# A change to a kernel

A Trainium2 kernel in raw Bass. Each change is traced through the code before it is run; then its result is given, and at the end why.

## The inputs

From the reference program:

~~~python
D_MODEL = 1024
BATCH = 1
SEQ = 1024
DEPTH = 1
MEM_LEN = 256
LN_EPS = 1e-5
DN_ALPHA = (2.0 * DEPTH) ** 0.25
DN_BETA = (8.0 * DEPTH) ** -0.25
DIL_GROUPS = ((128, 1), (512, 4), (2048, 16))
N_DIL_GROUPS = 3
DIL_HEADS = 4
DIL_HEAD_DIM = 128
DIL_WIDTH = DIL_HEADS * DIL_HEAD_DIM
DIL_GROUP_COLS = N_DIL_GROUPS * DIL_HEADS * DIL_HEAD_DIM
DIL_QKV_COLS = 3 * DIL_GROUP_COLS
DIL_BLOCK = 128
REL_BUCKETS = 32
REL_MAX_DIST = 2048
HG_HEADS = 4
HG_DK = 128
HG_DV = 128
HG_WIDTH = HG_HEADS * HG_DV
HG_COLS = 4 * HG_WIDTH
HG_I_OFF = DIL_QKV_COLS + HG_WIDTH
HG_CHUNK = 64
MEM_HEADS = 4
MEM_HEAD_DIM = 128
MEM_WIDTH = MEM_HEADS * MEM_HEAD_DIM
N_BRANCHES = 3
GATE_COLS = N_BRANCHES * D_MODEL
IN_COLS = DIL_QKV_COLS + HG_COLS + MEM_WIDTH + GATE_COLS
IN_SPLITS = (DIL_QKV_COLS, DIL_QKV_COLS + HG_COLS, DIL_QKV_COLS + HG_COLS + MEM_WIDTH)
PEER_HEADS = 8
PEER_N_KEYS = 128
PEER_N_EXPERTS = PEER_N_KEYS * PEER_N_KEYS
PEER_DHALF = 128
PEER_DKEY = 2 * PEER_DHALF
def setup_inputs(seed: int = 0) -> dict:
    key = jax.random.key(seed)
    ks = jax.random.split(key, 18)
    f32 = jnp.float32
    def nrm(k, shape, scale):
        return jax.random.normal(k, shape, f32) * scale
    col_scale = np.ones((IN_COLS,), np.float32)
    col_scale[2 * DIL_GROUP_COLS:3 * DIL_GROUP_COLS] = DN_BETA
    col_scale[HG_I_OFF:HG_I_OFF + HG_WIDTH] = DN_BETA
    mem_scale = np.concatenate([np.ones((MEM_WIDTH,)), np.full((MEM_WIDTH,), DN_BETA)]).astype(np.float32)
    d_inv = D_MODEL ** -0.5
    return {
        'x': nrm(ks[0], (BATCH, SEQ, D_MODEL), 1.0),
        'mem': nrm(ks[1], (BATCH, MEM_LEN, D_MODEL), 1.0),
        'w_in': nrm(ks[2], (DEPTH, D_MODEL, IN_COLS), d_inv) * jnp.asarray(col_scale),
        'b_gate': nrm(ks[3], (DEPTH, GATE_COLS), 0.1),
        'w_mem_kv': nrm(ks[4], (DEPTH, D_MODEL, 2 * MEM_WIDTH), d_inv) * jnp.asarray(mem_scale),
        'rel_bias': nrm(ks[5], (REL_BUCKETS, N_DIL_GROUPS * DIL_HEADS), 0.3),
        'hgrn_lb': nrm(ks[6], (DEPTH + 1, HG_HEADS * HG_DK), 0.1),
        'hgrn_norm_w': 1.0 + nrm(ks[7], (DEPTH, HG_WIDTH), 0.05),
        'w_branch': nrm(ks[8], (DEPTH, N_BRANCHES, DIL_WIDTH, D_MODEL), DIL_WIDTH ** -0.5 * DN_BETA),
        'w_out': nrm(ks[9], (DEPTH, D_MODEL, D_MODEL), d_inv * DN_BETA),
        'ln1_g': 1.0 + nrm(ks[10], (DEPTH, D_MODEL), 0.05),
        'ln1_b': nrm(ks[11], (DEPTH, D_MODEL), 0.02),
        'w_peer_q': nrm(ks[12], (DEPTH, D_MODEL, PEER_HEADS * PEER_DKEY), d_inv),
        'peer_sub_keys': nrm(ks[13], (DEPTH, PEER_HEADS, 2, PEER_N_KEYS, PEER_DHALF), PEER_DHALF ** -0.5),
        'peer_u': nrm(ks[14], (DEPTH, PEER_N_EXPERTS, D_MODEL), d_inv),
        'peer_v': nrm(ks[15], (DEPTH, PEER_N_EXPERTS, D_MODEL), DN_BETA),
        'ln2_g': 1.0 + nrm(ks[16], (DEPTH, D_MODEL), 0.05),
        'ln2_b': nrm(ks[17], (DEPTH, D_MODEL), 0.02),
    }
def setup_inputs(seed=0):
    import zlib
    import numpy as np
    out = dict(_drawn_inputs(seed))
    spreads = {}
    factors = {'b_gate': 3.343, 'rel_bias': 3.58, 'hgrn_norm_w': 3.003, 'ln2_b': 2.881}
    for name, (base, spread) in spreads.items():
        noise = np.random.default_rng([zlib.crc32(name.encode()), seed]).standard_normal(out[name].shape)
        drawn = base * np.exp(spread * noise) if base else spread * noise
        out[name] = __import__('jax').numpy.asarray(drawn.astype(out[name].dtype))
    for name, factor in factors.items():
        out[name] = (out[name] * factor).astype(out[name].dtype)
    return out
~~~

## The kernel

This version passes the check below. Parts that the changes do not touch are left out, as marked.

~~~python
import math
from contextlib import ExitStack
import numpy as np
import concourse.bass as bass
from concourse import mybir
F32 = mybir.dt.float32
F32R = mybir.dt.float32r
U32 = mybir.dt.uint32
ALU = mybir.AluOpType
ACT = mybir.ActivationFunctionType
AX = mybir.AxisListType.X
P = 128
S = 1024
D = 1024
KD = D // P
HALF = 512
NHALF = S // HALF
NB = HALF // P
NH = 4
# ... lines 20 to 22 left out
CH = 64
NCH = HALF // CH
PH = 8
# ... lines 26 to 37 left out
TOK = 4
# ... lines 39 to 47 left out
E_ROWS = 4
E_GROUPS = SLOTS // E_ROWS
E_MID, E_OUT, E_PQ = 8, 8, 8
G_OUT = E_MID * (D // P) // E_ROWS
G_PQ = G_OUT + E_OUT * (D // P // 2) // E_ROWS
C_Q, C_K, C_V = 0, G * NH * P, 2 * G * NH * P
C_HG = 3 * G * NH * P
C_MQ = C_HG + 4 * NH * P
C_GATE = C_MQ + NH * P
HEAD_TILES = [("f", C_HG), ("i", C_HG + 512), ("hq", C_HG + 1024), ("g", C_HG + 1536), ("mq", C_MQ)]
for _g in range(G):
# ... lines 59 to 64 stand in the diff
NT = T_PQ + 2 * PH
LATER = NT // 2 - T_MID // 2
def bucket_constants():
    exact = BUCKETS // 2
    onehot = np.zeros((BUCKETS, G, 384), np.float32)
    mask = np.zeros((NH, G, 384), np.float32)
    for g, dil in enumerate(DIL):
# ... lines 72 to 79 left out
def shape_constants():
    onehot, mask = bucket_constants()
    s, c = np.arange(P)[:, None], np.arange(P)[None, :]
    causal = ((s <= c) & (s // CH == c // CH)).astype(np.uint32)
    resets = (np.arange(HALF) % CH != 0).astype(np.float32)
    return {
# ... lines 86 to 88 left out
        "c_causal": np.tile(causal, (1, NB)),
# ... lines 90 to 94 left out
class Steps:
    def __init__(self, sem, names, seed=1):
        self.sem = sem
        self.seed = seed
        self.names = names
        self.n = len(names)
        self.at = {name: i + 1 for i, name in enumerate(names)}
        assert len(self.at) == self.n, "two steps of one name"
        self.emitted = 0
    def after(self, name, it):
        return (it + self.seed) * self.n + self.at[name]
    def mark(self, name):
        assert self.names[self.emitted % self.n] == name, (self.names[self.emitted % self.n], name)
        self.emitted += 1
        return self.sem, 1
# ... lines 110 to 114 left out
        self.before = {}
# ... lines 116 to 123 left out
DVE_HEAD = """fa key gm scan d1 inat qe ke d2 kl scm qa vt0 s0 s1 s2 s3 s4 s5 s6 s7 s8
# ... lines 125 to 127 left out
ACT_HEAD = """f i hq sg mq ln e1 e1n k0 e2 e3 kln q0 vn0 k1 x0_0 x0_1 x0_2 x0_3 ln0 xm_0 xm_1 xm_2 xm_3
# ... lines 129 to 143 left out
def layer(nc, A):
    x_d, out_d = A["x"], A["out"]
    w_in = A["w_in"].rearrange("l (k p) c -> p (l k) c", p=P)
    w_br = A["w_branch"].rearrange("l b (k p) c -> p (l b) k c", p=P)
    w_out = A["w_out"].rearrange("l (k p) c -> p (l k) c", p=P)
    w_pq = A["w_peer_q"].rearrange("l (k p) c -> p (l k) c", p=P)
# ... lines 150 to 167 left out
    with ctx:
        def sem(name):
            return ctx.enter_context(nc.semaphore(name))
        base = (nc.sbuf_base + 31) // 32 * 32
        top = [base, base]
        where = {}
        def at(name, shape, dt=F32, offset=None):
            size = (int(np.prod(shape[1:])) * 4 + 31) // 32 * 32
            if offset is None:
                offset = top[0]
# ... lines 178 to 188 left out
        causal = at("causal", [P, HALF], U32)
        resets = at("resets", [P, HALF])
        cols = at("cols", [P, 36])
        lbc = at("lbc", [P, 32])
        zero1 = at("zero1", [P, 1])
        state = at("state", [P, NH, P])
        km = at("km", [P, NH, MEM])
        vm = at("vm", [P, 2, NH * P])
        w_raw = [at(f"w_raw{i}", [P, KD, P]) for i in range(2)]
        w_hi = [at(f"w_hi{i}", [P, KD, P], F32R) for i in range(2)]
        w_lo = [at(f"w_lo{i}", [P, KD, P], F32R) for i in range(2)]
        x_hi = at("x_hi", [P, KD, HALF], F32R)
        x_lo = at("x_lo", [P, KD, HALF], F32R)
# ... lines 202 to 230 left out
        r_side = top[0]
# ... lines 232 to 238 left out
        o_hi = at("o_hi", [P, 3 * NH, HALF], F32R, offset=r_head)
        o_lo = at("o_lo", [P, 3 * NH, HALF], F32R)
        m_hi = at("m_hi", [P, KD, HALF], F32R)
        m_lo = at("m_lo", [P, KD, HALF], F32R)
        sgate = at("sgate", [P, 3, HALF])
        assert top[0] <= r_side
        macc = at("macc", [P, 2, HALF], offset=r_br)
# ... lines 246 to 248 left out
        r_top = top[0]
# ... lines 250 to 284 left out
        sk_n = at("sk_n", [P, 2 * PH, P])
        sk_t = at("sk_t", [P, 2 * PH, P])
        mem_n = at("mem_n", [P, 2, D])
        mem_t = at("mem_t", [P, KD, MEM])
        wkv = at("wkv", [P, KD, HALF])
        wvv = over("wvv", "x_hi", [P, KD, HALF])
        x_n = [at("x_n0", [P, NB, D], offset=r_side), at("x_n1", [P, NB, D], offset=r_top)]
        table = at("table", [P, ROWS, P], offset=r_c)
        u_ring = at("u_ring", [P, U_ROWS, D])
        score_in = at("score_in", [P, 2, 4, P])
        v_ring = at("v_ring", [P, V_TILES, D])
        h1 = at("h1", [P, D])
        res2 = at("res2", [P, D])
        g2 = at("g2", [P, D])
        b2 = at("b2", [P, D])
# ... lines 300 to 304 left out
        bst2 = at("bst2", [P, 2, 6])
        bmv2 = at("bmv2", [P, 4])
        assert top[0] <= where["coefe"]
# ... lines 308 to 313 stand in the diff
        def late_topk_tiles(free):
            def lay(name, buf, skip, shape, dt=F32):
                return nc.alloc_sbuf_tensor_at(name + "_own", list(shape), dt, offset=where[buf] + skip)
# ... lines 317 to 333 left out
            t.gsm = lay("gsm", "hot2_1", 1792, [P, 2, PH])
            t.gex = nc.alloc_sbuf_tensor_at("gex_own", [P, PH, TOPK], F32, offset=free)
            t.gout = nc.alloc_sbuf_tensor_at("gout_own", [P, SLOTS], F32, offset=free)
            t.first_head = [0] * 4
            return t
        assert where["hot1_1"] == where["hot1_0"] + 2 * D and where["bmv2"] + 32 + 4 * SLOTS <= where["coefe"]
        tk_tiles.append(late_topk_tiles(where["bmv2"] + 32))
        ps = [ctx.enter_context(nc.psum_tensor(f"ps{i}", [P, HALF], F32)) for i in range(6)]
# ... lines 342 to 345 left out
        const_in = sem("const_in")
        setup_in, kv_in = sem("setup_in"), sem("kv_in")
        bias_out = sem("bias_out")
# ... lines 349 to 354 stand in the diff
        hi_in = [sem(f"hi_in{i}") for i in range(2)]
        lo_in = [sem(f"lo_in{i}") for i in range(2)]
        hi_used = [sem(f"hi_used{i}") for i in range(2)]
        xn_in = sem("xn_in")
        stage = sem("stage")
        waited = sem("waited")
        PE = Steps(sem("pe_head"), PE_HEAD)
        V = Steps(sem("dve_head"), DVE_HEAD)
        AC = Steps(sem("act_head"), ACT_HEAD)
# ... lines 364 to 370 stand in the diff
        OA = Steps(sem("out_act"), "c0 c1".split())
        OV = Steps(sem("out_dve"), "r0 r1".split())
        res_in = sem("res_in")
        LV = Steps(sem("ln_dve"), [f"st{tb}" for tb in range(NB)] + [f"ag{tb}" for tb in range(NB)] + ["ep", "mg0", "rc", "sb0"]
                   + [f"{n}{tb}" for tb in range(1, NB) for n in ("mg", "sb")])
        LA = Steps(sem("ln_act"), ["sq"])
        h1_out = sem("h1_out")
        XP = Steps(sem("xt_pe"), [f"t{k}" for k in range(KD)])
        XA = Steps(sem("xt_act"), [f"hi{k}" for k in range(KD)])
        XV = Steps(sem("xt_dve"), [f"lo{k}" for k in range(KD)])
        QP = Steps(sem("pq_pe"), "Q0 Q1".split())
        QA = Steps(sem("pq_act"), "c0 c1".split())
        TP = Steps(sem("topk_pe"), [f"s{q}" for q in range(4)])
        TA = Steps(sem("topk_act"), ["ex"])
        TK = Steps(sem("topk_dve"), [f"{n}{q}" for q in range(4) for n in
                   "max at rest max2 at2 indf cand cmax cat crest cmax2 cat2 pos1_ pos2_ posf eq in got idx gsub".split()]
                   + "gsum grec gate".split())
# ... lines 388 to 393 left out
        e_in = [sem(f"e_in{s}") for s in range(E_ROWS)]
# ... lines 395 to 412 left out
        FA = Steps(sem("fin_act"), ["sq"], seed=0)
        FV = Steps(sem("fin_dve"), "st ag ep mg rc sb".split(), seed=0)
        p_out = sem("p_out")
        block = ctx.enter_context(nc.Block())
        def psum_by_residue(t, dil):
            return t.rearrange("p (j r) -> p r j", r=dil)
        def grouped(t, dil):
# ... lines 420 to 425 stand in the diff
            return dots_before(n, k) % U_ROWS
        def turn_item(n):
            return (NSUB + 1) * n
# ... lines 429 to 456 left out
        def cross(eng, n):
            eng.drain().then_inc(stage, 1)
            eng.wait_ge(stage, 3 * n)
# ... lines 460 to 463 left out
        def boundary(hf, k):
            return 2 + 6 * hf + k
        @block.sync
        def _(sp):
# ... lines 468 to 478 left out
            sp.dma_start(causal[:, :], A["c_causal"]).then_inc(const_in, 16)
# ... lines 480 to 492 left out
            with nc.allow_non_contiguous_dma(reason="rows of a diagonal-constant block"):
                for g in range(2):
                    for h in range(NH):
                        src = bass.AP(tensor=bias_skew.tensor, offset=(g * NH + h) * P * 384 + P - 1, ap=[[383, P], [1, 2 * P]])
                        sp.dma_start(tab[:, g * NH + h, :], src).then_inc(setup_dma, 16)
                        n += 1
                for h in range(NH):
                    for u in range(4):
                        src = bass.AP(tensor=bias_skew.tensor, offset=(2 * NH + h) * P * 384 + 31, ap=[[383, 32], [32, 2], [1, 32]])
                        dst = tab[32 * u:32 * u + 32, 2 * NH + h, :].rearrange("p (t k) -> p t k", t=2)[:, :, 32 * u:32 * u + 32]
                        sp.dma_start(dst, src).then_inc(setup_dma, 16)
# ... lines 504 to 512 left out
            assert SETUP_DMAS == 16 * n + 48
            sp.wait_ge(setup_dma, SETUP_DMAS)
            def save(n):
                sp.wait_ge(w_split[n % 2], 2 * (n // 2) + 4)
# ... lines 517 to 526 stand in the diff
                apart(sp)
                sp.dma_start(w_hi[b][:, :, :].bitcast(F32), hi).then_inc(hi_in[b], 16)
                sp.wait_ge(w_used[b], NT // 2 + m + 1)
                apart(sp)
                sp.dma_start(w_lo[b][:, :, :].bitcast(F32), lo).then_inc(lo_in[b], 16)
            def stored(n):
                return [t[bass.ds(n, 1)].rearrange("a p k c -> (a p) k c") for t in (wh_d, wl_d)]
# ... lines 534 to 539 left out
            def load_queries(hf, tb, q):
# ... lines 541 to 543 left out
                sp.dma_start(tk_tiles[hf].qs[q % 2][:, :, :],
                             qp_d[hf, 4 * q:4 * q + 4, :, bass.ds(P * tb, P)].rearrange("a p t -> p a t")).then_inc(qs_in[q % 2], 16)
            def load_topk():
                sp.dma_start(tk_tiles[0].skt[:, :, :], subkeys_t).then_inc(tk_in, 16)
                sp.dma_start(tk_tiles[0].iota[:, :], A["c_iota"]).then_inc(tk_in, 16)
                for t in range(2):
                    sp.wait_ge(qp_out[t], 16 * PH + 16)
            def edges(hf, h, it, g):
                sp.wait_ge(PE.sem, PE.after(f"pv{g}", it - 1))
                apart(sp)
                sp.wait_ge(V.sem, V.after(("l0b", "l1b", "l2b")[g], it - 1))
                apart(sp)
                if g == 0:
                    sp.dma_start(bias[:, 0, :], bias_tabs[1, bass.ds(h, 1)].rearrange("a p k -> (a p) k")).then_inc(edge_in[g], 16)
                sp.dma_start(bias[:, g + 1, :], bias_tabs[hf, bass.ds(g * NH + h, 1)].rearrange("a p k -> (a p) k")).then_inc(edge_in[g], 16)
                if hf == 1:
                    c = HALF - P if g == 0 else 0
                    sp.dma_start(kp[g][:, :], kspill[g, bass.ds(h, 1), :, c:HALF].rearrange("a p k -> (a p) k")).then_inc(edge_in[g], 16)
                    sp.dma_start(vp[g][:, :], vspill[g, bass.ds(h, 1), :, c:HALF].rearrange("a p k -> (a p) k")).then_inc(edge_in[g], 16)
            def load_ln(hf):
                sp.wait_ge(stage, 3 * boundary(hf, 2))
# ... lines 565 to 585 stand in the diff
                    for t, (name, c0) in enumerate(HEAD_TILES):
                        n = NT_HEAD * h + t
                        if name[0] == "k":
                            edges(0, h, h, int(name[1]))
                        if n >= 2:
                            save(n - 2)
# ... lines 592 to 606 stand in the diff
                            load_queries(0, h, (0, 1, 4, 7).index(t))
# ... lines 608 to 624 stand in the diff
                else:
                    second_half()
                sp.wait_ge(stage, 3 * boundary(hf, 3))
                sp.dma_start(h1_d[NB * hf:NB * hf + NB].rearrange("b p d -> p b d"), res[:, :, :]).then_inc(h1_out, 16)
# ... lines 629 to 631 left out
                else:
                    sp.wait_ge(stage, 3 * boundary(1, 4))
# ... lines 634 to 650 left out
            for p in range(NBLK + 1):
                for i in range(NTILE):
# ... lines 653 to 658 left out
                    if i == PICK_TILE + HALF_T and p + 3 < NBLK:
# ... lines 660 to 663 left out
                        if p == 1:
                            sp.dma_start(g2[:, :], A["ln2_g"].to_broadcast([P, D])).then_inc(par_in, 16)
                            sp.dma_start(b2[:, :], A["ln2_b"].to_broadcast([P, D])).then_inc(par_in, 16)
# ... lines 667 to 677 left out
            sp.wait_ge(p_out, 16 * NBLK)
        @block.gpsimd
        def _(pool):
            for b in range(2):
# ... lines 682 to 690 stand in the diff
                pool.wait_ge(w_used[b], m + 1)
                apart(pool)
# ... lines 693 to 699 stand in the diff
                    pool.wait_ge(e_dots, E_ROWS * g + s + 1)
                    if s == 0:
                        pool.wait_ge(e_blk, 48)
                        pool.tensor_copy(icole[:, r, :], pidxe[:, bass.ds(slot + k, E_ROWS)]).then_inc(e_idx, 1)
                        pool.wait_ge(e_idx, g + 1)
                    apart(pool)
                    pool.indirect_dma_start(out=e_ring[:, s, :], out_offset=None, in_=u_tab,
                                            in_offset=bass.IndirectOffsetOnAxis(ap=icole[:, r, s:s + 1], axis=0)).then_inc(e_in[s], 16)
            with pool.Fori(0, NH) as h:
                for t in range(NT_HEAD):
                    split_hi_lo(t % 2, NT_HEAD // 2 * h + t // 2)
            for hf in range(NHALF):
# ... lines 712 to 728 stand in the diff
            for n in range(1, NBLK):
                pool.wait_ge(pk_in[n % 2], 32 * (n // 2) + 32)
                for k in range(SLOTS):
                    pool.wait_ge(u_dots, dots_before(n, k) + 1)
                    pool.indirect_dma_start(
                        out=u_ring[:, slot_of(n, k), :], out_offset=None, in_=u_tab,
                        in_offset=bass.IndirectOffsetOnAxis(ap=pidx[n % 2][:, k:k + 1], axis=0)).then_inc(u_in[slot_of(n, k)], 16)
        @block.tensor
        def _(pe):
            pe.sem_inc(PE.sem, PE.n)
            for st in (MP, OP, XP, QP, TP):
# ... lines 740 to 777 left out
            def tile(n, hi, lo, k_n, out, ready=False):
                b, m = n
                if ready:
                    pe.wait_ge(hi_in[b], 16 * (m - NT // 2) + 16)
                else:
                    pe.wait_ge(w_split[b], 2 * (m - hf * (T_MID // 2)) + 3)
                for k in range(k_n):
                    first = pe.matmul(out, w_hi[b][:, k, :], hi[:, k, :], start=(k == 0), stop=False)
                    if k == 0:
                        first.then_inc(w_used[1 - b], 1)
                    pe.matmul(out, w_hi[b][:, k, :], lo[:, k, :], start=False, stop=False)
                if ready:
                    pe.wait_ge(lo_in[b], 16 * (m - NT // 2) + 16)
                else:
                    pe.wait_ge(w_split[b], 2 * (m - hf * (T_MID // 2)) + 4)
                for k in range(k_n):
                    last = pe.matmul(out, w_lo[b][:, k, :], hi[:, k, :], start=False, stop=(k == k_n - 1))
                    if ready and k == 0:
                        last.then_inc(hi_used[b], 1)
                return last
# ... lines 798 to 811 left out
            def transposed_half(src, it):
                for k in range(KD):
                    if k >= 4:
                        pe.wait_ge(XV.sem, XV.after(f"lo{k - 4}", it))
                    transposes(ps[turn_bank(k, it)], [src[:, tb, P * k:P * k + P] for tb in range(NB)]).then_inc(*XP.mark(f"t{k}"))
# ... lines 817 to 824 left out
            for hf in range(NHALF):
                t0 = hf * NT // 2
# ... lines 827 to 829 left out
                with pe.Fori(0, NH) as h:
# ... lines 831 to 840 left out
                    def project(t):
                        name, _ = HEAD_TILES[t]
# ... lines 843 to 973 left out
                    values(1, 0)
                    a("pn2")
                    prob_t(1, "2", 0)
# ... lines 977 to 998 stand in the diff
                        last.then_inc(e_raised, 1)
                with pe.Fori(1, KD) as j:
                    for t in range(NT_MID):
                        gated(j, t)
                cross(pe, boundary(hf, 2))
                with pe.Fori(0, KD // 2) as e:
                    it = KD // 2 * hf + e
                    for t in range(2):
                        pe.wait_ge(OA.sem, OA.after(f"c{t}", it - 1))
                        tile((t, t0 + T_OUT // 2 + e), m_hi, m_lo, KD, ps[t][:, :]).then_inc(*OP.mark(f"O{t}"))
# ... lines 1009 to 1013 left out
                cross(pe, boundary(hf, 3))
                with pe.Fori(0, PH // 2) as e2:
                    for e, t in ((2 * e2 + u, t) for u in range(2) for t in range(2)):
                        it = PH * hf + e
                        pe.wait_ge(QA.sem, QA.after(f"c{t}", it - 1))
                        tile((t, t0 + T_PQ // 2 + e), x_hi, x_lo, KD, ps[t][:, :]).then_inc(*QP.mark(f"Q{t}"))
                cross(pe, boundary(hf, 4))
                if hf == 0:
                    cross(pe, boundary(hf, 5))
# ... lines 1023 to 1110 left out
        def _(act):
            act.sem_inc(AC.sem, AC.n)
# ... lines 1113 to 1119 left out
            act.activation(cols[:, :], ps[0][:, 0:36], ACT.Copy).then_inc(setup_act, 1)
# ... lines 1121 to 1124 left out
            for q in range(4):
                act.wait_ge(setup_pe, 5 + q)
                act.activation(sk_t[:, 4 * q:4 * q + 4, :].rearrange("p a n -> p (a n)"), ps[4 + q % 2][:, :], ACT.Copy).then_inc(setup_act, 1)
            for q in range(4):
                act.wait_ge(setup_pe, 9 + q)
                act.activation(mem_t[:, 2 * q:2 * q + 2, :].rearrange("p a m -> p (a m)"), ps[6 + q % 2][:, :], ACT.Copy).then_inc(setup_act, 1)
            act.wait_ge(setup_pe, 13)
            for j in range(2):
                act.activation(km[:, 2 * j:2 * j + 2, :].rearrange("p a m -> p (a m)"), ps[j][:, :], ACT.Copy).then_inc(setup_act, 1)
            act.wait_ge(setup_pe, 14)
            for m in range(2):
                act.activation(vm[:, m, :], ps[2 + m][:, :], ACT.Copy).then_inc(setup_act, 1)
            cross(act, 1)
            def split_hi(it):
# ... lines 1139 to 1150 stand in the diff
            def store_topk(hf, tb):
                it = NB * hf + tb
                act.wait_ge(TK.sem, TK.after("gate", it))
                apart(act)
                act.dma_start(idx_d[bass.ds(it, 1)].rearrange("a p k -> (a p) k"), tk_tiles[hf].idxu[:, :]).then_inc(tk_out, 16)
                act.dma_start(gate_d[bass.ds(it, 1)].rearrange("a p k -> (a p) k"), tk_tiles[hf].gout[:, :]).then_inc(tk_out, 16)
# ... lines 1157 to 1159 left out
            for hf in range(NHALF):
                t0 = hf * NT // 2
                split_hi(2 * hf)
                cross(act, boundary(hf, 0))
                with act.Fori(0, NH) as h:
# ... lines 1165 to 1167 left out
                    def v(name, back=0):
                        act.wait_ge(V.sem, V.after(name, it - back))
                    def me(name):
                        act.wait_ge(AC.sem, AC.after(name, it))
                    def copy(step, out, in_, func=ACT.Copy, **kw):
                        return act.activation(out, in_, func, **kw).then_inc(*AC.mark(step))
# ... lines 1174 to 1180 left out
                    def exps(g, i, source, tag):
                        for b in range(NB):
                            act.activation(prob[i][:, b, :], source(b), ACT.Exp, bias=stat[:, g, 0, b:b + 1],
                                           scale=(SCALE if tag == "m" else 1.0), accum_out=stat[:, g, 1, b:b + 1]).then_inc(*AC.mark(f"x{tag}_{b}"))
                    def normalise(g, tag, i):
# ... lines 1186 to 1188 left out
                        last.then_inc(*AC.mark("pn" + tag))
# ... lines 1190 to 1197 left out
                    def spill(g):
                        if hf == 0:
                            me(f"vn{g}")
                            act.dma_start(kspill[g, bass.ds(h, 1)].rearrange("a p k -> (a p) k"), k_t[:, g, :]).then_inc(spilled[g], 16)
                            act.dma_start(vspill[g, bass.ds(h, 1)].rearrange("a p k -> (a p) k"), v_n[:, g, :]).then_inc(spilled[g], 16)
# ... lines 1203 to 1311 left out
                    me("er1")
                    copy("er2", msum[:, :], msum[:, :], ACT.Exp, scale=-1.0)
                    if hf == 1:
                        store_topk(0, h)
# ... lines 1316 to 1337 stand in the diff
                        act.activation(mixt[:, t, :], ps[t][:, :], ACT.Copy).then_inc(*OA.mark(f"c{t}"))
                act.wait_ge(LV.sem, LV.after("ep", hf))
                act.activation(bmv[:, :, 3:4], bmv[:, :, 2:3], ACT.Sqrt).then_inc(*LA.mark("sq"))
                split_hi(2 * hf + 1)
                cross(act, boundary(hf, 3))
                def query(e, t):
                    it = PH * hf + e
                    act.wait_ge(QP.sem, QP.after(f"Q{t}", it))
                    act.wait_ge(qp_out[t], 16 * it + 16)
                    act.activation(qst[t][:, :], ps[t][:, :], ACT.Copy).then_inc(*QA.mark(f"c{t}"))
# ... lines 1348 to 1360 stand in the diff
                    e_gelus()
                cross(act, boundary(hf, 4))
                if hf == 0:
                    cross(act, boundary(hf, 5))
            def turn_out(n):
# ... lines 1366 to 1368 left out
                act.activation(by_slot[:, :, :].rearrange("p a t -> p (a t)"), build_bank(turn_item(n))[:, 0:3 * P], ACT.Copy).then_inc(build_out, 1)
            def scale(n, sub):
                t0 = TOK * sub
                act.wait_ge(hot_one, NSUB * n + sub + 1)
                for m in range(TOK):
                    last = act.activation(hot1[sub % 2][:, m, :], hot1[sub % 2][:, m, :], ACT.Copy, scale=by_slot[:, 2, t0 + m:t0 + m + 1])
                last.then_inc(hot_scaled, 1)
            def pair_out(n, sub):
                t0, r0 = TOK * sub, first_row(n)
                near = min(P, ROWS - r0)
                src = build_bank(pair_item(n, sub))[:, :].rearrange("p (t i) -> p t i", i=P)
                act.wait_ge(paired, NSUB * n + sub + 1)
                if n == 0 and sub == 0:
                    for t in range(2):
                        act.wait_ge(qp_out[t], 16 * PH * NHALF + 16)
                last = act.activation(table[:, r0:r0 + near, t0:t0 + TOK].rearrange("p i t -> p t i"), src[:, :, 0:near], ACT.Copy)
# ... lines 1385 to 1399 left out
            def high_parts(p, i):
# ... lines 1401 to 1409 left out
                act.activation(split_v[m % 2][0][:, :], v_ring[:, j % V_TILES, :], ACT.Copy).then_inc(high_made, 1)
# ... lines 1411 to 1442 left out
        def _(dve):
            dve.sem_inc(V.sem, V.n)
# ... lines 1445 to 1448 left out
            dve.sem_inc(e_dots, E_ROWS)
# ... lines 1450 to 1487 left out
                def mark(name):
                    return TK.mark(f"{name}{q}")
# ... lines 1490 to 1589 left out
            for hf in range(NHALF):
# ... lines 1591 to 1601 left out
                with dve.Fori(0, NH) as h:
# ... lines 1603 to 1676 left out
                    for c in range(NCH):
# ... lines 1678 to 1681 left out
                        dve.scalar_tensor_tensor(out=out, in0=chain[:, c, :], scalar=he3[:, CH * c + CH - 1:CH * c + CH],
                                                 in1=job(f"u{c % 2}")[:, P * (c // 2):P * (c // 2) + P], op0=ALU.mult, op1=ALU.add).then_inc(*V.mark(f"s{c + 1}"))
# ... lines 1684 to 1693 left out
                    for j in range(2):
                        p(f"qm{'ab'[j]}")
                        dve.tensor_reduce(out=stat[:, 3, 3, 2 * j:2 * j + 2], in_=pairs(f"qm{'ab'[j]}"), axis=AX, op=ALU.max).then_inc(*V.mark(f"mxm{'ab'[j]}"))
                    me("mxmb")
                    dve.tensor_scalar(out=stat[:, 3, 0, :], in0=stat[:, 3, 3, :], scalar1=-SCALE, scalar2=None, op0=ALU.mult).then_inc(*V.mark("nmm"))
# ... lines 1699 to 1704 left out
                    dve.scalar_tensor_tensor(out=ht[:, :], in0=job("ho")[:, :], scalar=cols[:, head_col(32)], in1=hg[:, :],
                                             op0=ALU.mult, op1=ALU.mult).then_inc(*V.mark("ho1"))
# ... lines 1707 to 1716 left out
                    dve.tensor_copy(ptc[1][:, :], job("p0c")[:, :]).then_inc(*V.mark("c0c"))
# ... lines 1718 to 1720 left out
                    dve.tensor_copy(ptc[0][:, :], job("pmc")[:, :]).then_inc(*V.mark("cmc"))
# ... lines 1722 to 1732 left out
                    dve.tensor_copy(ptc[0][:, :], job("p1c")[:, :]).then_inc(*V.mark("c1c"))
# ... lines 1734 to 1737 left out
                    dve.tensor_copy(ptc[1][:, :], job("p2c")[:, :]).then_inc(*V.mark("c2c"))
# ... lines 1739 to 1750 left out
                    tt("ew", og[:, :, :], og[:, :, :], lseb[:, :, :], ALU.mult)
# ... lines 1752 to 1757 left out
                    tt("eo", branch[:, head_col(0), :].rearrange("p a t -> p (a t)"), og[:, 0, :], msum[:, :], ALU.mult)
                cross(dve, boundary(hf, 1))
                for b in range(3):
                    part = slice(NH * b, NH * b + NH)
                    dve.tensor_copy(o_hi[:, part, :], branch[:, part, :]).then_inc(o_split, 1)
                    dve.wait_ge(o_split, 6 * hf + 2 * b + 1)
                    dve.tensor_tensor(out=o_lo[:, part, :], in0=branch[:, part, :], in1=o_hi[:, part, :].bitcast(F32), op=ALU.subtract).then_inc(o_split, 1)
                dve.wait_ge(o_split, 6 * hf + 6)
                apart(dve)
                with dve.Fori(0, KD) as j:
                    it = KD * hf + j
                    def m(name):
                        dve.wait_ge(MV.sem, MV.after(name, it))
                    for b in range(3):
                        if hf == 1:
                            e_rows(2 * b, 2 * b + 2, E_MID // E_ROWS * j, E_MID * j)
                        dve.wait_ge(MA.sem, MA.after(f"s{b}", it))
# ... lines 1775 to 1781 stand in the diff
                            m(f"a{b}")
                    if hf == 1:
                        e_rows(6, 8, E_MID // E_ROWS * j, E_MID * j)
                    mh = m_hi[:, bass.ds(j, 1), :].rearrange("p a t -> p (a t)")
                    ml = m_lo[:, bass.ds(j, 1), :].rearrange("p a t -> p (a t)")
                    dve.tensor_copy(mh, macc[:, 0, :]).then_inc(*MV.mark("hi"))
                    m("hi")
                    dve.tensor_tensor(out=ml, in0=macc[:, 0, :], in1=mh.bitcast(F32), op=ALU.subtract).then_inc(*MV.mark("lo"))
                cross(dve, boundary(hf, 2))
                dve.wait_ge(res_in, 48 * (hf + 1))
                def out_rows(first, last):
                    with dve.Fori(first, last) as e:
                        it = KD // 2 * hf + e
                        for t in range(2):
                            if hf == 1:
                                e_rows(4 * t, 4 * t + 4, G_OUT + E_OUT // E_ROWS * e, E_ROWS * G_OUT + E_OUT * e)
                            dve.wait_ge(OP.sem, OP.after(f"T{t}", it))
                            r = res[:, :, bass.ds(2 * P * e + P * t, P)]
                            dve.scalar_tensor_tensor(out=r, in0=r, scalar=ALPHA, in1=ps[2 + t][:, :].rearrange("p (b c) -> p b c", b=NB),
                                                     op0=ALU.mult, op1=ALU.add).then_inc(*OV.mark(f"r{t}"))
# ... lines 1802 to 1817 left out
                for tb in range(NB):
                    dve.scalar_tensor_tensor(out=res[:, tb, :], in0=res[:, tb, :], scalar=bmv[:, tb, 0:1], in1=ln_g[:, :],
                                             op0=ALU.subtract, op1=ALU.mult).then_inc(*LV.mark(f"mg{tb}"))
# ... lines 1821 to 1825 left out
                    dve.scalar_tensor_tensor(out=res[:, tb, :], in0=res[:, tb, :], scalar=bmv[:, tb, 3:4], in1=ln_b[:, :],
                                             op0=ALU.mult, op1=ALU.add).then_inc(*LV.mark(f"sb{tb}"))
# ... lines 1828 to 1845 left out
            def hots(n, sub):
                t0 = TOK * sub
# ... lines 1848 to 1859 left out
            def dot(n, k):
# ... lines 1861 to 1863 left out
                dve.tensor_tensor_reduce(out=u_ring[:, slot_of(n, k), :], in0=u_ring[:, slot_of(n, k), :], in1=h1_up[:, :, :].rearrange("p c n -> p (c n)"),
                                         scale=1.0, scalar=0.0, op0=ALU.mult, op1=ALU.add, accum_out=coef[:, k:k + 1]).then_inc(u_dots, 1)
            def coefficients(n):
                dve.wait_ge(u_gelu, n)
                dve.tensor_tensor(out=coef[:, :], in0=coef[:, :], in1=pgate[n % 2][:, :], op=ALU.mult).then_inc(u_coef, 1)
# ... lines 1869 to 1952 left out
~~~

## The check

Each version is built for the chip and then run in the instruction-level simulator with its race detector on. The run must end, and the outputs must be finite and agree with the reference within bounds. A version can fail by a data race, a semaphore race, a deadlock, NaN or inf, wrong values, a read of memory that it has not written, or a refusal by the build. The simulator fills memory that was never written with NaN and refuses most reads of bytes that still belong to an earlier tile.

## Change 1, to the kernel above

~~~diff
--- before.py
+++ after.py
@@ -59,6 +59,7 @@
     HEAD_TILES += [(f"k{_g}", C_K + 512 * _g), (f"v{_g}", C_V + 512 * _g), (f"q{_g}", C_Q + 512 * _g)]
 NT_HEAD = len(HEAD_TILES)
 NT_MID = 6
+MID_K = [D // P] * 3 + [4] * 3
 T_MID = NH * NT_HEAD
 T_OUT = T_MID + KD * NT_MID
 T_PQ = T_OUT + KD
@@ -308,6 +309,14 @@
         key_u = at("key_u", [P, 2, SLOTS], U32, offset=where["hot2_0"])
         key_f = at("key_f", [P, 2, SLOTS], offset=where["hot2_1"])
         coef = coefe
+        def raw_at(name, offset, k):
+            return nc.alloc_sbuf_tensor_at(name, [P, k, P], F32, offset=offset)
+        assert where["state"] + 12 * NH * P <= where["w_raw0"] and where["causal"] + 4 * KD * P <= where["cols"]
+        raw_mid = [[raw_at(f"raw_mid{hf}_{t}", o, MID_K[t]) for t, o in zip(range(2, NT_MID), offsets)] for hf, offsets in enumerate((
+            [r_side + 2048 * i for i in (0, 2, 3, 4)],
+            [where["causal"]] + [where["state"] + 2048 * i for i in range(3)]))]
+        raw_pq = [raw_at(f"raw_pq{b}", r_top + 4 * NB * D + 4096 * b, KD) for b in range(2)]
+        assert r_top + 4 * NB * D + 8192 <= where["m_hi"]
         split_v = [[nc.alloc_sbuf_tensor_at(f"split_v{part}_{i}", [P, D], F32R, offset=where["u_ring"] + (2 * i + part) * D * 4)
                     for part in range(2)] for i in range(2)]
         split_c = [nc.alloc_sbuf_tensor_at(f"split_c{i}", [P, 2, 2, P], F32R, offset=where[f"hot1_{i}"]) for i in range(2)]
@@ -349,6 +358,8 @@
         setup_dma = sem("setup_dma")
         setup_pe, setup_act, setup_dve = sem("setup_pe"), sem("setup_act"), sem("setup_dve")
         w_landed = [sem(f"w_landed{i}") for i in range(2)]
+        raw_in = [sem(f"raw_in{t}") for t in range(2, NT_MID)]
+        raw_pq_in = [sem(f"raw_pq_in{b}") for b in range(2)]
         w_split = [sem(f"w_split{i}") for i in range(2)]
         w_used = [sem(f"w_used{i}") for i in range(2)]
         w_saved = [sem(f"w_saved{i}") for i in range(2)]
@@ -364,7 +375,7 @@
         BY = {"A": AC, "V": V}
         edge_in = [sem(f"edge_in{g}") for g in range(G)]
         spilled = [sem(f"spilled{g}") for g in range(G)]
-        MP = Steps(sem("mid_pe"), "G0 B0 G1 B1 G2 B2".split())
+        MP = Steps(sem("mid_pe"), "G0 G1 G2 B0 B1 B2".split())
         MA = Steps(sem("mid_act"), "s0 s1 s2".split())
         MV = Steps(sem("mid_dve"), "g0 g1 a1 g2 a2 hi lo".split())
         OP = Steps(sem("out_pe"), "O0 O1 T0 T1".split())
@@ -420,6 +431,18 @@
             return t.rearrange("p (r j) -> p r j", r=dil)
         def apart(eng):
             eng.sem_inc(waited, 1)
+        def first_raw(hf):
+            return T_MID // 2 + hf * (KD + KD // 2 + PH // 2)
+        def mid_raw(hf, j, t):
+            if t < 2:
+                return w_raw[t], w_landed[t], 16 * (first_raw(hf) + j) + 16
+            return raw_mid[hf][t - 2], raw_in[t - 2], 16 * (KD * hf + j) + 16
+        def out_raw(hf, e, t):
+            return w_raw[t], w_landed[t], 16 * (first_raw(hf) + KD + e) + 16
+        def pq_raw(hf, half, odd, t):
+            if odd:
+                return raw_pq[t], raw_pq_in[t], 16 * (PH // 2 * hf + half) + 16
+            return w_raw[t], w_landed[t], 16 * (first_raw(hf) + KD + KD // 2 + half) + 16
         def dots_before(n, k):
             return SLOTS * (n - 1) + k
         def slot_of(n, k):
@@ -517,10 +540,11 @@
                 apart(sp)
                 sp.dma_start(wh_d[n], w_hi[n % 2][:, :, :].bitcast(F32)).then_inc(w_saved[n % 2], 16)
                 sp.dma_start(wl_d[n], w_lo[n % 2][:, :, :].bitcast(F32)).then_inc(w_saved[n % 2], 16)
-            def weight(b, m, src, k=KD):
-                sp.wait_ge(w_split[b], 2 * m + 2)
+            def weight(b, m, raw, src, behind, k=KD):
+                buf, landed, _ = raw
+                sp.wait_ge(w_split[b], 2 * (m - behind) + 4)
                 apart(sp)
-                sp.dma_start(w_raw[b][:, 0:k, :], src).then_inc(w_landed[b], 16)
+                sp.dma_start(buf[:, 0:k, :], src).then_inc(landed, 16)
             def ready(b, m, src):
                 hi, lo = src
                 sp.wait_ge(hi_used[b], m + 1)
@@ -565,21 +589,20 @@
                 sp.dma_start(res[:, :, :], x_d[0, hf * HALF:(hf + 1) * HALF, :].rearrange("(b p) d -> p b d", p=P)).then_inc(res_in, 16)
                 sp.dma_start(ln_g[:, :], A["ln1_g"].to_broadcast([P, D])).then_inc(res_in, 16)
                 sp.dma_start(ln_b[:, :], A["ln1_b"].to_broadcast([P, D])).then_inc(res_in, 16)
-            def mid_weight(skip, j, t):
-                b, m = t // 2, T_MID // 2 + NT_MID // 2 * j + t // 2
-                if t % 2 == 0:
-                    weight(t % 2, skip + m, w_in[:, :, bass.ds(C_GATE + b * D + P * j, P)])
-                else:
-                    weight(t % 2, skip + m, w_br[:, b, :, bass.ds(P * j, P)], NH)
-            def late_weights(hf, skip):
+            def mid_weight(hf, j, t, behind):
+                b, m = t % 3, LATER * hf + T_MID // 2 + NT_MID // 2 * j + t // 2
+                src = w_in[:, :, bass.ds(C_GATE + b * D + P * j, P)] if t < 3 else w_br[:, b, :, bass.ds(P * j, P)]
+                weight(t % 2, m, mid_raw(hf, j, t), src, behind, MID_K[t])
+            def late_weights(hf):
                 for e in range(KD // 2):
                     if e == 1:
                         load_ln(hf)
                     for t in range(2):
-                        weight(t, skip + T_OUT // 2 + e, w_out[:, :, 2 * P * e + P * t:2 * P * e + P * t + P])
-                with sp.Fori(0, PH) as e:
+                        weight(t, LATER * hf + T_OUT // 2 + e, out_raw(hf, e, t), w_out[:, :, 2 * P * e + P * t:2 * P * e + P * t + P], 1 if e else 3)
+                for e in range(PH):
                     for t in range(2):
-                        weight(t, skip + T_PQ // 2 + e, w_pq[:, :, bass.ds(2 * P * e + P * t, P)])
+                        weight(t, LATER * hf + T_PQ // 2 + e, pq_raw(hf, e // 2, e % 2, t),
+                               w_pq[:, :, 2 * P * e + P * t:2 * P * e + P * t + P], 2 if e else 1)
             def first_half():
                 sp.wait_ge(stage, 3 * (boundary(0, 0) - 1))
                 for h in range(NH):
@@ -592,15 +615,19 @@
                         sp.dma_start(w_raw[n % 2][:, :, :], w_in[:, :, c0 + P * h:c0 + P * h + P]).then_inc(w_landed[n % 2], 16)
                 for n in (T_MID - 2, T_MID - 1):
                     save(n)
-                with sp.Fori(0, KD) as j:
+                for t in range(NT_MID):
+                    mid_weight(0, 0, t, 1 if t < 2 else 3)
+                with sp.Fori(1, KD) as j:
                     for t in range(NT_MID):
-                        mid_weight(0, j, t)
-                late_weights(0, 0)
+                        mid_weight(0, j, t, 3)
+                late_weights(0)
             def second_half():
                 sp.wait_ge(stage, 3 * (boundary(1, 0) - 1))
                 for b in range(2):
                     sp.wait_ge(w_saved[b], 32 * (T_MID // 2) + 32)
                 load_topk()
+                for t in range(2):
+                    mid_weight(1, 0, t, 1)
                 with sp.Fori(0, NH) as h:
                     for t, (name, c0) in enumerate(HEAD_TILES):
                         if t in (0, 1, 4, 7):
@@ -608,17 +635,16 @@
                         if name[0] == "k":
                             edges(1, h, NH + h, int(name[1]))
                         ready(t % 2, NT_HEAD // 2 * h + t // 2, stored(NT_HEAD * h + t))
-                for t in range(2):
-                    mid_weight(LATER, 0, t)
+                sp.wait_ge(stage, 3 * boundary(1, 1))
+                mid_weight(1, 0, 2, 3)
                 sp.wait_ge(tk_out, 32 * NB + 32)
-                sp.wait_ge(stage, 3 * boundary(1, 1))
                 load_e_block()
-                for t in range(2, NT_MID):
-                    mid_weight(LATER, 0, t)
+                for t in range(3, NT_MID):
+                    mid_weight(1, 0, t, 3)
                 with sp.Fori(1, KD) as j:
                     for t in range(NT_MID):
-                        mid_weight(LATER, j, t)
-                late_weights(1, LATER)
+                        mid_weight(1, j, t, 3)
+                late_weights(1)
             for hf in range(NHALF):
                 if hf == 0:
                     first_half()
@@ -682,9 +708,9 @@
                 pool.sem_inc(w_split[b], 2)
             pool.memset(zero1[:, :], 0.0).then_inc(zero_set, 1)
             pool.wait_ge(zero_set, 1)
-            def split_lo_only(b, m, k=KD):
+            def split_lo_only(b, m, raw, k=KD):
                 pool.wait_ge(w_split[b], 2 * m + 3)
-                pool.tensor_tensor(out=w_lo[b][:, 0:k, :], in0=w_raw[b][:, 0:k, :], in1=w_hi[b][:, 0:k, :].bitcast(F32),
+                pool.tensor_tensor(out=w_lo[b][:, 0:k, :], in0=raw[:, 0:k, :], in1=w_hi[b][:, 0:k, :].bitcast(F32),
                                    op=ALU.subtract).then_inc(w_split[b], 1)
             def split_hi_lo(b, m):
                 pool.wait_ge(w_landed[b], 16 * m + 16)
@@ -693,7 +719,7 @@
                 pool.wait_ge(w_saved[b], 32 * m + 32)
                 pool.tensor_tensor(out=w_hi[b][:, :, :], in0=w_raw[b][:, :, :],
                                    in1=zero1[:, :].unsqueeze(2).to_broadcast([P, KD, P]), op=ALU.add).then_inc(w_split[b], 1)
-                split_lo_only(b, m)
+                split_lo_only(b, m, w_raw[b])
             def u_rows(first, last, group, slot):
                 for k in range(first, last):
                     s, r, g = k % E_ROWS, k // E_ROWS % 2, group + k // E_ROWS
@@ -712,17 +738,17 @@
                 t0 = LATER * hf
                 with pool.Fori(0, KD) as j:
                     for t in range(NT_MID):
-                        split_lo_only(t % 2, t0 + T_MID // 2 + NT_MID // 2 * j + t // 2, KD if t % 2 == 0 else NH)
-                        if hf == 1:
-                            u_rows(E_MID * t // NT_MID, E_MID * (t + 1) // NT_MID, E_MID // E_ROWS * j, E_MID * j)
+                        split_lo_only(t % 2, t0 + T_MID // 2 + NT_MID // 2 * j + t // 2, mid_raw(hf, j, t)[0], MID_K[t])
+                        if hf == 1 and t >= 2:
+                            u_rows(E_MID * (t - 2) // 4, E_MID * (t - 1) // 4, E_MID // E_ROWS * j, E_MID * j)
                 with pool.Fori(0, KD // 2) as e:
                     for t in range(2):
-                        split_lo_only(t, t0 + T_OUT // 2 + e)
+                        split_lo_only(t, t0 + T_OUT // 2 + e, w_raw[t])
                         if hf == 1:
                             u_rows(E_OUT * t // 2, E_OUT * (t + 1) // 2, G_OUT + E_OUT // E_ROWS * e, E_ROWS * G_OUT + E_OUT * e)
                 with pool.Fori(0, PH // 2) as e:
                     for t in range(4):
-                        split_lo_only(t % 2, t0 + T_PQ // 2 + 2 * e + t // 2)
+                        split_lo_only(t % 2, t0 + T_PQ // 2 + 2 * e + t // 2, pq_raw(hf, e, t // 2, t % 2)[0])
                         if hf == 1:
                             u_rows(E_PQ * t // 4, E_PQ * (t + 1) // 4, G_PQ + E_PQ // E_ROWS * e, E_ROWS * G_PQ + E_PQ * e)
             pool.wait_ge(stage, 3 * boundary(1, 4))
@@ -977,22 +1003,26 @@
                     prob_t(1, "2", 1)
                     lse_rows(2)
                     values(2, 1)
-                cross(pe, boundary(hf, 1))
                 def gated(j, t):
                     it = KD * hf + j
-                    b, name = t // 2, f"{'GB'[t % 2]}{t // 2}"
+                    b = t % 3
                     n = (t % 2, t0 + T_MID // 2 + NT_MID // 2 * j + t // 2)
-                    if t % 2 == 0:
-                        pe.wait_ge(MA.sem, MA.after(f"s{(b - 1) % 3}", it - (b == 0)))
-                        last = tile(n, x_hi, x_lo, KD, ps[0][:, :])
+                    if t < 3:
+                        pe.wait_ge(MA.sem, MA.after(f"s{b}", it - 1))
+                        last = tile(n, x_hi, x_lo, KD, ps[b][:, :])
                     else:
-                        pe.wait_ge(MV.sem, MV.after(f"g{(b - 1) % 3}", it - (b == 0)))
+                        pe.wait_ge(MV.sem, MV.after(f"g{b}", it - 1))
                         pe.wait_ge(o_split, 6 * hf + 2 * b + 2)
-                        last = tile(n, o_hi[:, NH * b:NH * b + NH, :], o_lo[:, NH * b:NH * b + NH, :], NH, ps[1][:, :])
-                    last.then_inc(*MP.mark(name))
-                for t in range(NT_MID):
+                        last = tile(n, o_hi[:, NH * b:NH * b + NH, :], o_lo[:, NH * b:NH * b + NH, :], NH, ps[3 + b][:, :])
+                    last.then_inc(*MP.mark(f"{'GB'[t // 3]}{b}"))
+                pe.wait_ge(V.sem, V.after("vt2", NH * hf + NH - 1))
+                gated(0, 0)
+                pe.wait_ge(AC.sem, AC.after("q2", NH * hf + NH - 1))
+                gated(0, 1)
+                cross(pe, boundary(hf, 1))
+                for t in range(2, NT_MID):
                     gated(0, t)
-                    if hf == 1 and t == 0:
+                    if hf == 1 and t == 2:
                         pe.wait_ge(e_blk, 48)
                         for c in range(2):
                             last = pe.matmul(h1_up[:, c, :], ident[:, :], h1e[:, HALF * c:HALF * c + HALF], start=True, stop=True)
@@ -1139,12 +1169,13 @@
                 for k in range(KD):
                     act.wait_ge(XP.sem, XP.after(f"t{k}", it))
                     act.activation(x_hi[:, k, :], ps[turn_bank(k, it)][:, :], ACT.Copy).then_inc(*XA.mark(f"hi{k}"))
-            def weight_hi(b, m, k=KD):
-                act.wait_ge(w_landed[b], 16 * (m - hf * (T_MID // 2)) + 16)
+            def weight_hi(b, m, raw, k=KD):
+                buf, landed, count = raw
+                act.wait_ge(landed, count)
                 act.wait_ge(w_used[b], m + 1)
                 apart(act)
                 act.wait_ge(w_saved[b], 32 * (T_MID // 2) + 32)
-                act.activation(w_hi[b][:, 0:k, :], w_raw[b][:, 0:k, :], ACT.Copy).then_inc(w_split[b], 1)
+                act.activation(w_hi[b][:, 0:k, :], buf[:, 0:k, :], ACT.Copy).then_inc(w_split[b], 1)
             def gate_exps(hf, tb):
                 act.wait_ge(TK.sem, TK.after("gsub3", NB * hf + tb))
                 act.activation(tk_tiles[hf].gex[:, :, :], tk_tiles[hf].gex[:, :, :], ACT.Exp).then_inc(*TA.mark("ex"))
@@ -1316,22 +1347,30 @@
                 if hf == 0:
                     for g in range(G):
                         act.wait_ge(spilled[g], 32 * NH + 32)
-                cross(act, boundary(hf, 1))
-                with act.Fori(0, KD) as j:
+                def mid_hi(j, t):
+                    weight_hi(t % 2, t0 + T_MID // 2 + NT_MID // 2 * j + t // 2, mid_raw(hf, j, t), MID_K[t])
+                def mid_gates(j):
                     it = KD * hf + j
                     for b in range(3):
-                        n = t0 + T_MID // 2 + NT_MID // 2 * j + b
-                        weight_hi(0, n)
-                        weight_hi(1, n, NH)
                         act.wait_ge(MP.sem, MP.after(f"G{b}", it))
                         act.wait_ge(MV.sem, MV.after(f"g{b}", it - 1))
-                        act.activation(sgate[:, b, :], ps[0][:, :], ACT.Sigmoid,
+                        act.activation(sgate[:, b, :], ps[b][:, :], ACT.Sigmoid,
                                        bias=cols[:, bass.ds(KD * b + j, 1)]).then_inc(*MA.mark(f"s{b}"))
+                        mid_hi(j, 3 + b)
+                for t in range(2):
+                    mid_hi(0, t)
+                cross(act, boundary(hf, 1))
+                mid_hi(0, 2)
+                mid_gates(0)
+                with act.Fori(1, KD) as j:
+                    for t in range(3):
+                        mid_hi(j, t)
+                    mid_gates(j)
                 cross(act, boundary(hf, 2))
                 with act.Fori(0, KD // 2) as e:
                     it = KD // 2 * hf + e
                     for t in range(2):
-                        weight_hi(t, t0 + T_OUT // 2 + e)
+                        weight_hi(t, t0 + T_OUT // 2 + e, out_raw(hf, e, t))
                     for t in range(2):
                         act.wait_ge(OP.sem, OP.after(f"O{t}", it))
                         act.wait_ge(OP.sem, OP.after(f"T{t}", it - 1))
@@ -1348,13 +1387,15 @@
                     act.wait_ge(QA.sem, QA.after(f"c{t}", it))
                     apart(act)
                     act.dma_start(qp_d[hf, bass.ds(2 * e + t, 1)].rearrange("a p k -> (a p) k"), qst[t][:, :]).then_inc(qp_out[t], 16)
-                weight_hi(0, t0 + T_PQ // 2)
-                weight_hi(1, t0 + T_PQ // 2)
+                def query_hi(e, t):
+                    weight_hi(t, t0 + T_PQ // 2 + e, pq_raw(hf, e // 2, e % 2, t))
+                query_hi(0, 0)
+                query_hi(0, 1)
                 query(0, 0)
-                with act.Fori(1, PH) as e:
-                    weight_hi(0, t0 + T_PQ // 2 + e)
+                for e in range(1, PH):
+                    query_hi(e, 0)
                     query(e - 1, 1)
-                    weight_hi(1, t0 + T_PQ // 2 + e)
+                    query_hi(e, 1)
                     query(e, 0)
                 query(PH - 1, 1)
                 if hf == 1:
@@ -1775,7 +1816,7 @@
                         dve.wait_ge(MP.sem, MP.after(f"B{b}", it))
                         if b == 0:
                             dve.wait_ge(MV.sem, MV.after("lo", it - 1))
-                        dve.tensor_tensor(out=macc[:, min(b, 1), :], in0=ps[1][:, :], in1=sgate[:, b, :], op=ALU.mult).then_inc(*MV.mark(f"g{b}"))
+                        dve.tensor_tensor(out=macc[:, min(b, 1), :], in0=ps[3 + b][:, :], in1=sgate[:, b, :], op=ALU.mult).then_inc(*MV.mark(f"g{b}"))
                         if b:
                             m(f"g{b}")
                             dve.tensor_tensor(out=macc[:, 0, :], in0=macc[:, 0, :], in1=macc[:, 1, :], op=ALU.add).then_inc(*MV.mark(f"a{b}"))
~~~

### Trace

1. The diff, hunk by hunk.
 - `MID_K` gives the depths of the six mid tiles: 8, 8, 8, 4, 4, 4.
 - `raw_mid` and `raw_pq` are new SBUF views for raw weights, placed over older areas.
 - `raw_in` (4) and `raw_pq_in` (2) are new DMA semaphores.
 - `MP` order becomes G0 G1 G2 B0 B1 B2.
 - `mid_raw`, `out_raw` and `pq_raw` return buffer, semaphore and count; `first_raw` gives the index their w_landed counts start from.
 - SP: `weight` takes `raw` and `behind`; the mid, out and query loads are re-timed; the second half's first two mid loads move ahead of its head.
 - Pool: `split_lo_only` reads `raw`; mid `u_rows` run at t = 2..5.
 - PE: gates go to ps[0..2], branches to ps[3..5]; two gates run before `cross(pe, boundary(hf, 1))`.
 - ACT: `weight_hi` uses `raw`; mid work is regrouped; the query loop is unrolled.
 - DVE reads `ps[3 + b]`.

2. Constants. NT_HEAD = 14, T_MID = 56, T_OUT = 104, T_PQ = 112, NT = 128, LATER = 36. Tiles per parity in a half are 28 head, 24 mid, 4 out and 8 query. Of the split tiles, w_raw[b] takes 28 + 8 + 4 + 4 in half 0 and 16 in half 1. `first_raw(0)` = 28 and `first_raw(1)` = 28 + 16 = 44, which match.

3. Do the landing counts fit? Half 0, mid j=0 t=0 waits 16·28+16 = 464, the 29th DMA on w_landed[0]. Out e=0 uses index 36, query half=0 uses 40, and half=3 uses 43. Half 1 begins at 44. raw_in reaches 16·(8·hf+j)+16, one DMA per j. raw_pq_in uses 4·hf+half. All agree.

4. Can a raw buffer be overwritten before both splits have read it, or two DMAs share one semaphore in flight? `sp.wait_ge(w_split[b], 2 * (m - behind) + 4)` waits for tile m−behind. In mid there are three tiles per parity per j, so behind=3 names the last user of the same t. Out e=0 has m=52 and needs tile 49, t<2 of j=7. Out e=1 has behind=1. Query e=0 follows out e=3; e≥1 with behind=2 names the same raw buffer, or for e=1 the last out tile. Half 1 mid m=64, behind=1, waits 130, meaning tile 63 is split, while w_raw was last used at tile 62. Closed, and each landing semaphore has one DMA outstanding.

5. With prefetch, can ACT's hi of m+1 and Pool's lo of m both increment w_split[b] unordered? Landing no longer implies that lo(m) is done. ACT still has `act.wait_ge(w_used[b], m + 1)` for its own m, met by the first matmul of the next tile on the other buffer. PE reached that after waiting `2 * (...) + 4`, which is lo of the previous tile in b. The chain lo(m) → PE → w_used → hi(m+1) orders them. The same chain protects w_hi and w_lo from being overwritten under a matmul.

6. Does the early gate pair deadlock? At the end of its head ACT does `mid_hi(0, t)` for t=0,1, then crosses. Hi(0) needs the last head tile started. PE's `gated(0, 0)` then runs; its first matmul raises w_used[1], releasing hi(1); Pool supplies lo for both. Both raw tiles are loaded without boundary 1: in half 1 SP issues them before the head. PE then crosses. For half 1, Pool's t=0,1 now carry no `u_rows`, so no wait on `e_blk` sits before lo(1). Closed.

7. The steady mid cycle. ACT makes hi 0,1,2, then sigmoid b and hi 3+b. Hi(2) needs tile 1 started; hi(3) needs tile 2 started; hi(4) needs B0 started, and B0 needs only hi/lo(3), `g0` of it−1 and o_split. Hi(5) needs B1. At the next j, tile 0 needs s0 of the previous j, already issued. Sigmoid b waits `g{b}` of it−1, fed by an earlier B tile. No cycle.

8. Pool against DVE in half 1, j=0: rows are 0–1 at t=2, 2–3 at t=3, 4–5 at t=4, 6–7 at t=5. e_dots is seeded 4, so k=4 wants 5, the dot of row 0, done by `e_rows(0, 2)` before b=0. k=6,7 want rows 2,3, done before b=1 and after B0, whose lo was issued at t=3. At j=1 t=2, rows 4,5 are wanted, done after B0 and B1. At t=3, rows 6,7 are wanted after B2, whose lo is already made. No cycle.

9. The E load sits after `mid_weight(1, 0, 2, 3)`, which needs only boundary(1,1). PE's `e_blk` wait is now after t=2, whose raw data precedes that load. tk_out comes from ACT's head. Closed.

10. PSUM. ps[0..5] are each 512 fp32, one bank. Each G bank is rewritten after `s{b}` of it−1, each B bank after `g{b}` of it−1. The Trainium skill's PSUM page makes simultaneous access to one bank and quadrant by two engines an error; these waits keep the parties apart. For the early pair, `vt2` and `q2` of the last head are waited. They are consistent with the two last projections, t=12 and 13, alternating banks 0 and 1. The job-to-bank table and `h1_up`'s allocation are left out; six tensors followed by uses of ps[6], ps[7] fit `h1_up` in the last two banks, but this is not printed.

11. Does `raw_mid[1]` destroy live data? causal and resets give 4096 bytes; state plus km give 6144. Their visible uses are in setup and the head, and SP waits `stage` for boundary(1,1) first. `zero1` lies outside the range. Setup does not reload them later. Closed as far as printed.

12. Does `raw_mid[0]` collide? It covers r_side to r_side+10240, and its half-0 loads at j=0 wait only for head splits, not boundary(0,1). The owners of r_side in the left-out lines decide the rest. Half 1 alone waits for the boundary before its later mid loads; that fits side buffers idle in half 0. Open, but with no visible conflict.

13. `raw_pq` starts 16 KiB past r_top, after x_n1, and must end before m_hi by assertion. Its first load follows the split of an out tile, and ACT made that after boundary(hf,2), so o_hi and o_lo are dead. Other tenants are left out.

14. Legality. Views are [P,8,P] and [P,4,P], and each slice `0:k` fits. Pool and ACT touch SBUF in these splits, ACT reading fp32 and writing F32R as before. `mark` order in PE is G0 G1 before the cross, then G2 B0 B1 B2, and six per loop trip; ACT marks s0 s1 s2 each time. The unrolled query loop keeps order hi(e,0), query(e−1,1), hi(e,1), query(e,0). Pool's `pq_raw(hf, e, t // 2, t % 2)` gives the same buffer as SP's `e // 2, e % 2`.

15. Weighing. Counts, reuse distances, split order and wait cycles all close. The riskiest new access is the early DMA into `raw_mid[0]` at r_side during head 3 of half 0. A hidden overlay in use there, with no wait between, would be a data race. The forecast is a pass.

Verdict before the run: it passes the check (chance of passing: 76 in 100).

### Result

The version passed the check. It also gave the right result on a Trainium2 chip.

## Why change 1 passed

A near version deadlocked:

~~~text
DeadlockException: Deadlock detected!
simulate(): machine quiescent with 48 timeline(s) still parked — deadlock:
  core 0 I-1126: parked on SemWait { wait: SyncWait { sync_type: semaphore, id: 129, ant_name: Some("stage"), wait_mode: sem_ge_imm, wait_value: Some(27), wait_reg: None }, receive_overhead_ns: 0 }
  core 0 I-16074: parked on SemWait { wait: SyncWait { sync_type: semaphore, id: 108, ant_name: Some("w_landed0"), wait_mode: sem_ge_imm, wait_value: Some(1168), wait_reg: None }, receive_overhead_ns: 4 }
[cut]
~~~

From that version to this one:

~~~diff
--- before.py
+++ after.py
@@ -433,5 +433,5 @@
             eng.sem_inc(waited, 1)
         def first_raw(hf):
-            return T_MID // 2 + hf * (T_MID // 2 + KD + KD // 2 + PH // 2)
+            return T_MID // 2 + hf * (KD + KD // 2 + PH // 2)
         def mid_raw(hf, j, t):
             if t < 2:
~~~

The landing counts are where the near version broke. In half 1 the head tiles go through `ready` straight into `w_hi` and `w_lo`, so they never raise `w_landed`. In half 0, each parity sends 28 head loads, 8 mid loads (`t < 2`), 4 out loads and 4 even query loads through `w_raw`: 44 DMAs, 704. The next DMA brings 720, which is what `first_raw(1)` = 28 + 16 = 44 asks for. The line `return T_MID // 2 + hf * (KD + KD // 2 + PH // 2)` keeps this right.

The near version added `T_MID // 2` a second time. Its `first_raw(1)` is 72, so `mid_raw` asks for 16·72 + 16 = 1168, exactly the value in the message for `w_landed0`. All loads together make 60, or 960, so the wait can never be met. That parked waiter is likely ACT in `mid_hi(0, 0)`, which precedes `cross(act, boundary(hf, 1))`. Boundary (1, 1) is 9, and 3·9 = 27, the `stage` value another instruction is parked on; the message names no engine. The deciding rule comes from the code: a wait must ask for at least the count its semaphore has once the awaited transfer lands, and never for more than that semaphore receives.

The trace in hindsight. The forecast was right. Step 3 decided it: index 43 ends half 0 and 44 begins half 1, as the recount gives. Steps 4 to 8 closed reuse, split order and wait cycles, and their values recount correctly.



Steps 10, 12 and 13 rested partly on left-out lines: the bank table, the placing of `h1_up`, the owners of `r_side`, and the other tenants near `raw_pq`. Step 11 closed only "as far as printed". The simulator pass found no fault in these places for this program, and the chip run gave the right result; neither shows the hidden lines.

To carry over. When a change moves some DMAs to other buffers and gives each its own semaphore, recount for every semaphore only the transfers that still raise it, above all where a later phase skips that path, and compare the first wait after the skip.
